# A change to a kernel

A Trainium2 kernel in Tile. Each change is traced through the code before it is run; then its result is given, and at the end why.

## The inputs

From the reference program:

~~~python
D_MODEL = 1024
BATCH = 1
SEQ = 512
DEPTH = 2
GRID_W = 64
CTX_LEN = 256
N_MIXERS = 2
N_GLA_LAYERS = (DEPTH + 1) // 2
N_MLA_LAYERS = DEPTH // 2
EPS = 1e-6
GLA_HEADS = 4
GLA_DK = D_MODEL // 2 // GLA_HEADS
GLA_DV = D_MODEL // GLA_HEADS
GLA_GATE_RANK = 16
GLA_GATE_NORMALIZER = 16.0
GLA_CHUNK = 64
GLA_IN = 2 * GLA_HEADS * GLA_DK + 2 * GLA_HEADS * GLA_DV
MLA_HEADS = 8
MLA_NOPE = 128
MLA_ROPE = 64
MLA_QK = MLA_NOPE + MLA_ROPE
MLA_V = 128
MLA_Q_RANK = 384
MLA_KV_RANK = 256
MLA_DOWN = MLA_Q_RANK + MLA_KV_RANK + MLA_ROPE
ROPE_THETA = 10000.0
ROPE_FREQS = MLA_ROPE // 4
Q_BLOCK = 128
D_FF = 2816
CONV_W = 3
kernel_name = 'hybrid_gla_mla_convffn_prefix_dit'
~~~

The reference program's inputs, by name, type and shape:

~~~text
x: float32 [1, 512, 1024]
c: float32 [1, 1024]
ctx: float32 [1, 256, 1024]
c_ctx: float32 [1024]
w_ada: float32 [2, 1024, 6144]
b_ada: float32 [2, 6144]
norm_mix: float32 [2, 1024]
norm_ffn: float32 [2, 1024]
gla_w_in: float32 [1, 1024, 3072]
gla_gate_w1: float32 [1, 2, 1024, 16]
gla_gate_w2: float32 [1, 2, 16, 512]
gla_gate_b: float32 [1, 2, 512]
gla_out_norm: float32 [1, 256]
gla_w_out: float32 [1, 1024, 1024]
mla_w_down: float32 [1, 1024, 704]
mla_q_lora_norm: float32 [1, 384]
mla_kv_lora_norm: float32 [1, 256]
mla_w_uq: float32 [1, 384, 1536]
mla_w_ukv: float32 [1, 256, 2048]
mla_q_norm: float32 [1, 192]
mla_k_norm: float32 [1, 192]
mla_w_out: float32 [1, 1024, 1024]
ffn_w_up: float32 [2, 1024, 5632]
ffn_conv_w: float32 [2, 3, 5632]
ffn_conv_b: float32 [2, 5632]
ffn_w_down: float32 [2, 2816, 1024]
~~~

## The kernel

This version passes the check below. Parts that the changes do not touch are left out, as marked.

~~~python
import math
from contextlib import ExitStack, contextmanager
import concourse.bass as bass
import concourse.tile as tile
from concourse import mybir
F32 = mybir.dt.float32
F32R = mybir.dt.float32r
BF16 = mybir.dt.bfloat16
I32 = mybir.dt.int32
AF = mybir.ActivationFunctionType
ALU = mybir.AluOpType
AX = mybir.AxisListType
PSUM = bass.MemoryType.PSUM
DRAM = bass.MemoryType.DRAM
P = 128
D = 1024
KT = 8
L = 512
C = 256
T = L + C
EPS = 1e-6
NF = 22
GROUPS = ((0, 2), (2, 4), (6, 4), (10, 4), (14, 4), (18, 4))
LAT = (0, L)
CTX = (L, T)
NPE = 2
# ... lines 27 to 38 left out
NV = V_C + 16
K_ID = 0
# ... lines 41 to 54 stand in the diff
def run_all(g):
    for _ in g:
        pass
class Net:
    def __init__(self, tc, a):
# ... lines 60 to 72 stand in the diff
                o += [("wuq", 0, 0), ("wuq", 0, 1)]
                o += [("wmd", n) for n in (3, 4, 5)]
                o += [("wukv", 0), ("wukv", 1)]
# ... lines 76 to 82 stand in the diff
                        o += [("wup", layer, x[0]), ("wup", layer, NF + x[0])]
# ... lines 84 to 90 stand in the diff
        f0, gs = GROUPS[gi]
        ups = [("up", i) for i in range(f0, f0 + gs)]
        downs = [("down", *GROUPS[gi - 1], c) for c in range(4)] if gi else []
        if gi == len(GROUPS) - 1:
# ... lines 95 to 100 left out
    def source(self, key):
        a, (name, *x) = self.a, key
        if name == "wdn":
            layer, f0, gs, c = x
            return a["wdn"][layer, c, :, f0 : f0 + gs].rearrange("p f n -> p (f n)"), gs * 256
        if name == "wuq":
            hp, half = x
            return (a["wuq"][hp, :, :768], 768) if half == 0 else (a["wuq"][hp, :, 768:], 384)
        if name == "womh":
# ... lines 110 to 135 stand in the diff
    def stage(self, name="ws"):
        return self.WS.tile([P, 1024], F32, tag="ws", name=name)
    def mm3(self, out, wh, wl, xh, xl, first, last):
        mm = self.nc.tensor.matmul
        mm(out, wh, xh, start=first, stop=False)
        mm(out, wh, xl, start=False, stop=False)
        mm(out, wl, xh, start=False, stop=last)
    def G(self, name):
        return self.ps.tile([P, 1024], F32, tag="G", name=name, bufs=self.banks["G"])
    def m(self, name, tag="m"):
        return self.ps.tile([P, 512], F32, tag=tag, name=name, bufs=self.banks[tag])
    @contextmanager
    def phase(self, name, bufs, **banks):
        tc = self.tc
        with tc.tile_pool(name="ws" + name, bufs=bufs, reuse_waits="tile") as self.WS:
            with tc.tile_pool(name="ps" + name, bufs=1, space=PSUM, reuse_waits="tile") as self.ps:
                self.banks = banks
                yield
    def lin(self, w, H, segs, done, nk=KT, k0=0, cols=None):
        G = self.G("G")
        for lo, hi in segs:
            for k in range(nk):
                ks = slice(k * P, (k + 1) * P) if cols is None else cols(k)
                x, y = H[0][k0 + k][:, lo:hi], H[1][k0 + k][:, lo:hi]
                self.mm3(G[:, lo:hi], w[0][:, ks], w[1][:, ks], x, y, k == 0, k == nk - 1)
# ... lines 161 to 175 stand in the diff
            else:
                nc.gpsimd.tensor_tensor(wa, wa, self.cb[:, c], op=ALU.mult)
                nc.scalar.activation(wa, wa, AF.Identity, accum_out=col)
    def ada_bias(self, layer, chunk, conds):
        nc = self.nc
        for c in conds:
            m = self.mod[layer][:, c, chunk * 8 : chunk * 8 + 8]
            b = V_BADA[layer] + chunk * 8
            nc.vector.tensor_tensor(m, m, self.vec[:, b : b + 8], op=ALU.add)
    def ada_chunk(self, layer, ch, conds=(0, 1)):
        for nt in range(8):
            self.ada(layer, ch, nt, conds)
            yield 1.0
        self.ada_bias(layer, ch, conds)
    def gain(self, layer, which, conds):
        nc = self.nc
        v = (V_NM, V_NF)[which][layer]
        out = self.const.tile([P, 2, KT], F32, name=f"gain{layer}{which}", tag=f"gain{layer}{which}")
        ch = 1 + 3 * which
        for c in conds:
            nc.vector.scalar_tensor_tensor(
                out[:, c], self.mod[layer][:, c, ch * 8 : ch * 8 + 8], 1.0, self.vec[:, v : v + 8], op0=ALU.add, op1=ALU.mult
            )
        return out
    def rstd(self, out, ss, inv_n):
        nc = self.nc
        nc.vector.tensor_scalar(out, ss, inv_n, EPS, op0=ALU.mult, op1=ALU.add)
        n = out.shape[-1]
        nc.gpsimd.tensor_tensor(out, out, self.mhalf[:, :n], op=ALU.pow)
    def colsum(self, sq, nt, name):
        ps = self.m(name)
        for j in range(nt):
            self.nc.tensor.matmul(ps[:, j : j + 1], sq[:, j * P : (j + 1) * P], self.ones[:, 0:1], start=True, stop=True)
        return ps
    def row_scale(self, pool, acc, nt, rows):
        nc = self.nc
        ps = self.colsum(acc, nt, "ssq")
# ... lines 213 to 219 stand in the diff
        nc = self.nc
        if first:
            nc.scalar.activation(acc[:, :n], x, AF.Square)
        else:
            sq = pool.tile([P, L], F32, tag="nsq", name="nsq", bufs=1)
            nc.scalar.activation(sq[:, :n], x, AF.Square)
            nc.vector.tensor_tensor(acc[:, :n], acc[:, :n], sq[:, :n], op=ALU.add)
    def new_H(self):
        return [[self.H.tile([P, T], F32R, tag=t, name=t) for _ in range(KT)] for t in ("hh", "hl")]
    def norm_seg(self, pool, X, layer, which, cond, seg, g, H):
        nc = self.nc
        lo, hi = seg
        n = hi - lo
        acc = pool.tile([P, L], F32, tag="nacc", name="nacc", bufs=1)
        for k in range(KT):
            self.sumsq(pool, acc, X[k][:, lo:hi], k == 0, n)
        rows = self.m("rows")
        self.row_scale(pool, acc, n // P, rows)
        rb = pool.tile([P, L], F32, tag="nrb", name="nrb", bufs=1)
        nc.scalar.copy(rb[:, :n], rows[:, :n])
        for k in range(KT):
            y = pool.tile([P, L], F32, tag="ny", name="ny", bufs=2)
            nc.vector.tensor_tensor(y[:, :n], X[k][:, lo:hi], rb[:, :n], op=ALU.mult)
            sh = 3 * which * 8 + k
            nc.scalar.activation(
                y[:, :n], y[:, :n], AF.Identity, bias=self.mod[layer][:, cond, sh : sh + 1], scale=g[:, cond, k : k + 1]
            )
            self.split(H[0][k][:, lo:hi], H[1][k][:, lo:hi], y[:, :n])
    def setup(self, ctx):
        tc, nc, a = self.tc, self.nc, self.a
        self.const = ctx.enter_context(tc.tile_pool(name="const", bufs=1))
        self.W = ctx.enter_context(tc.tile_pool(name="W", bufs=3))
        self.dram = ctx.enter_context(tc.tile_pool(name="dram", bufs=1, space=DRAM))
        cst = self.const
        self.vec = cst.tile([P, NV], F32, name="vec")
        self.kon = cst.tile([P, NK], F32, name="kon")
        self.mod = [cst.tile([P, 2, 48], F32, name=f"mod{i}") for i in range(2)]
        self.ones = cst.tile([P, P], F32, name="ones")
        self.mhalf = cst.tile([P, 16], F32, name="mhalf")
        nc.vector.memset(self.ones, 1.0)
        nc.vector.memset(self.mhalf, -0.5)
        self.ident = self.kon[:, K_ID : K_ID + P]
# ... lines 262 to 298 stand in the diff
                nc.scalar.activation(acc, X[k], AF.Square)
            else:
                sq = st.tile([P, T], F32, tag="sq", name="sq", bufs=2)
                nc.scalar.activation(sq, X[k], AF.Square)
                nc.vector.tensor_tensor(acc, acc, sq, op=ALU.add)
        G = self.G("Grb")
# ... lines 305 to 315 stand in the diff
        mu = [self.m("mu") for _ in range(2)]
        outs = [(Gq[:, :L], Gq[:, L:T]), (Gk[:, :L], Gk[:, L:T]), (mr[0], mr[1][:, :C]), (mu[0][:96], mu[1][:96, :C])]
        w = [(w[i][0], w[i][1], P) for i in range(3)] + [(g1[0], g1[1], 96)]
        gain = st.tile([P, 2, KT], F32, name="gain00")
# ... lines 320 to 326 stand in the diff
                nc.vector.tensor_scalar(m, m, self.vec[:, b : b + 1], None, op0=ALU.add)
            v = V_NM[0] + k
            nc.vector.tensor_scalar(
                gain[:, :, k], self.mod[0][:, :, 8 + k], 1.0, self.vec[:, v : v + 1], op0=ALU.add, op1=ALU.mult
            )
            y = st.tile([P, T], F32, tag="y", name="y", bufs=2)
            nc.vector.tensor_tensor(y, X[k], rb, op=ALU.mult)
            for c, (lo, hi) in enumerate((LAT, CTX)):
                nc.scalar.activation(
                    y[:, lo:hi], y[:, lo:hi], AF.Identity, bias=self.mod[0][:, c, k : k + 1], scale=gain[:, c, k : k + 1]
                )
            self.split(H[0][k], H[1][k], y)
# ... lines 339 to 343 left out
    def gla(self, og_stack):
# ... lines 345 to 347 left out
        st = stp.enter_context(tc.tile_pool(name="start", bufs=1))
        H, (Gq, Gk, mr, mu) = self.start(st)
        stp.close()
        self.Hc = H
        ogp = og_stack.enter_context(tc.tile_pool(name="og", bufs=1, side="right", reuse_waits="tile"))
        with ExitStack() as ctx:
            g = self.g = ctx.enter_context(tc.tile_pool(name="gla", bufs=1, reuse_waits="tile"))
# ... lines 355 to 368 left out
            og = [ogp.tile([P, 2, T], F32, tag=f"og{h}", name=f"og{h}") for h in range(4)]
# ... lines 370 to 460 left out
    def values(self, s, hd):
        nc, H = self.nc, self.Hc
        wv = [self.get(("wv", hd, 0)), self.get(("wv", hd, 1))]
        v = s["v"] = self.g.tile([P, 6, 256], F32, tag="v", name="v", bufs=2)
        for t in range(6):
            if t % 2 == 0:
                pair = self.m("vps", "v")
            ps = pair[:, t % 2 * 256 : (t % 2 + 1) * 256]
            for k in range(KT):
                wh, wl = (w[:, (k % 4) * 256 : (k % 4 + 1) * 256] for w in wv[k // 4])
# ... lines 471 to 475 left out
    def core(self, s, hd, out, late=False):
# ... lines 477 to 482 left out
        for d in range(2):
            kt = g.tile([P, 6, P], F32, tag=f"KT{d}", name=f"KT{d}", bufs=1)
# ... lines 485 to 491 left out
        def scores(b):
            ps = self.m("scp")
            for d in range(2):
                nc.tensor.matmul(ps[:, d * P : (d + 1) * P], K[d][:, blk[b]], Q[d][:, blk[b]], start=True, stop=True)
            A = At[:, b]
            nc.vector.tensor_tensor(A, ps[:, P : 2 * P], self.kon[:, K_DIAG2 : K_DIAG2 + P], op=ALU.mult)
            nc.vector.copy_predicated(A, self.kon[:, K_UP : K_UP + P].bitcast(I32), ps[:, :P])
# ... lines 499 to 520 left out
        ss = g.tile([P, 6], F32, tag="ss", name="ss", bufs=1)
# ... lines 522 to 539 left out
        for i in range(2):
# ... lines 541 to 543 left out
            for lo, hi in (LAT, CTX):
# ... lines 545 to 552 left out
                yield 0.11 * (hi - lo) / P
    def gla_out(self, og, npool):
        nc, a = self.nc, self.a
        O = self.new_H()
        for k in range(KT):
            self.split(O[0][k], O[1][k], og[k // 2][:, k % 2])
        X = []
        for n in range(KT):
# ... lines 561 to 573 stand in the diff
        for lo, hi in segs:
            col = chunk * 8 + n
            c = 1 if lo >= L else 0
            self.nc.vector.scalar_tensor_tensor(
                x[:, lo:hi], G[:, lo:hi], self.mod[layer][:, c, col : col + 1], x[:, lo:hi], op0=ALU.mult, op1=ALU.add
            )
    def ffn(self, X, H, layer, segs, first, extra, last):
        tc, nc, a = self.tc, self.nc, self.a
        n = segs[-1][1]
# ... lines 583 to 588 stand in the diff
                        i = x[0]
                        store[i] = self.ffn_up(f, H, layer, segs, i, first if i == 0 else None)
                        extra(i)
# ... lines 592 to 601 stand in the diff
        z = [f.tile([P, n], F32, tag=f"z{half}", name=f"z{half}", bufs=2) for half in range(2)]
        ws = [self.get(("wup", layer, half * NF + i)) for half in range(2)] if first else None
        if first:
            Gs = [self.G("Gu") for _ in range(2)]
            off = L - first[0][1]
            for lo, hi in first:
                for k in range(KT):
                    ks = slice(k * P, (k + 1) * P)
                    for w, G in zip(ws, Gs):
                        x, y = H[0][k][:, lo:hi], H[1][k][:, lo:hi]
                        self.mm3(G[:, off + lo : off + hi], w[0][:, ks], w[1][:, ks], x, y, k == 0, k == KT - 1)
            for half in range(2):
# ... lines 614 to 622 left out
        self.split(ph, pl, z[0])
        return ph, pl
    def conv(self, zt, G, layer, j, segs):
        nc = self.nc
        n = segs[-1][1]
        cw = [self.vec[:, V_CW + (layer * 3 + w) * 44 + j : V_CW + (layer * 3 + w) * 44 + j + 1] for w in range(3)]
        cb = self.vec[:, V_CB + layer * 44 + j : V_CB + layer * 44 + j + 1]
        nc.scalar.activation(zt, G[:, :n], AF.Identity, bias=cb, scale=cw[1])
        for lo, hi in segs:
            nc.vector.scalar_tensor_tensor(
                zt[:, lo + 1 : hi], G[:, lo : hi - 1], cw[0], zt[:, lo + 1 : hi], op0=ALU.mult, op1=ALU.add
            )
# ... lines 635 to 642 stand in the diff
            cols = lambda k: slice(k * 256 + i * P, k * 256 + (i + 1) * P)
            run_all(self.lin(w, O, segs, lambda G: self.residual(X[n], G, layer, 5, n, segs), nk=gs, cols=cols))
# ... lines 645 to 667 left out
    def compress(self, p, q, H, which, tiles, segs, whole, first=False):
        nc = self.nc
        v0 = V_QL if which == "q" else V_KVL
        st = self.cst.setdefault(which, dict(h={}, l={}))
        if "acc" not in st:
            st["acc"] = q.tile([P, whole], F32, tag="cacc" + which, name="cacc", bufs=1)
        def take(i, G, segs):
            lo, hi = segs[0][0], segs[-1][1]
            if i not in st["h"]:
                st["h"][i] = p.tile([P, whole], F32R, name=f"c{which}h{i}", tag=f"c{which}h{i}")
                st["l"][i] = p.tile([P, whole], F32R, name=f"c{which}l{i}", tag=f"c{which}l{i}")
            gv = self.vec[:, v0 + i : v0 + i + 1]
            self.sumsq(q, st["acc"][:, lo:hi], G[:, lo:hi], i == 0, hi - lo)
            ch, cl = st["h"][i][:, lo:hi], st["l"][i][:, lo:hi]
# ... lines 682 to 684 left out
        ws = [self.get(("wmd", n0 + i)) for i in tiles[:2]] if first else []
# ... lines 686 to 696 left out
    def low_rank_scale(self, p, which, n, lo, hi):
# ... lines 698 to 702 left out
        nt = (hi - lo) // P
        rs, r2 = (r[k + which][:, lo // P : hi // P] for k in ("r", "r2"))
        ps = self.colsum(self.cst[which]["acc"][:, lo:hi], nt, "css")
        self.rstd(rs, ps[:, :nt], 1.0 / n)
        nc.vector.tensor_tensor(r2, rs, rs, op=ALU.mult)
    def mla_down(self, X, H, g, p, pq, q, npool):
# ... lines 709 to 714 left out
        kt = q.tile([P, 6, 64], F32, name="kt")
# ... lines 716 to 728 left out
        self.pre = "m"
        run_all(self.mla_uq(q, 0))
        self.pre = "pre"
# ... lines 732 to 735 left out
        sq = q.tile([P, 6, 64], F32, name="ksq")
        nc.scalar.activation(sq, kt, AF.Square)
        ss = q.tile([P, 6], F32, name="kss")
        nc.vector.tensor_reduce(ss, sq, axis=AX.X, op=ALU.add)
        rk = q.tile([P, 6], F32, name="krs")
        self.rstd(rk, ss, 1.0 / 64)
        nc.vector.tensor_tensor(kt, kt, rk.unsqueeze(2).broadcast_to([P, 6, 64]), op=ALU.mult)
        kr = q.tile([P, 6, 2, 64], F32, name="krr")
# ... lines 744 to 768 left out
    def mla_uq(self, p, hp):
        nc, r = self.nc, self.rr
        w = [self.get(("wuq", hp, i)) for i in range(2)]
        qr = self.qr = self.mq.tile([P, 4, 2, 192], F32, tag="qr", name="qr", bufs=1)
        for t in range(4):
            ps = self.m("uq", self.pre)
            ts = slice(t * P, (t + 1) * P)
            for k in range(3):
                ch, cl = r["cq"][k]
                wh, wl = (x[:, (k % 2) * 384 : (k % 2 + 1) * 384] for x in w[k // 2])
                self.mm3(ps[:, :384], ch[:, ts], cl[:, ts], wh, wl, k == 0, k == 2)
            nc.scalar.copy(qr[:, t].rearrange("p h f -> p (h f)"), ps[:, :384])
            yield 1.46
        q8 = qr.rearrange("p t h f -> p (t h) f")
# ... lines 783 to 789 stand in the diff
            nc.vector.tensor_reduce(s8[:, 1, i4], sq[:, :, 128:], axis=AX.X, op=ALU.add)
        nc.vector.tensor_scalar(s8[:, 0], s8[:, 0], 1.0 / 128, None, op0=ALU.mult)
        nc.vector.tensor_scalar(s8[:, 1], s8[:, 1], 1.0 / 64, None, op0=ALU.mult)
        self.head_rstd([ss[:, c] for c in range(2)], ss.rearrange("p c t h -> p (c t h)"), "q", 4, 2)
        nc.vector.tensor_tensor(q8[:, :, :128], q8[:, :, :128], s8[:, 0].unsqueeze(2).broadcast_to([P, 8, 128]), op=ALU.mult)
        nc.vector.tensor_tensor(q8[:, :, 128:], q8[:, :, 128:], s8[:, 1].unsqueeze(2).broadcast_to([P, 8, 64]), op=ALU.mult)
    def head_rstd(self, parts, flat, name, nt, nh):
        nc, r = self.nc, self.rr
        r2 = r["r2" + name][:, :nt].unsqueeze(2).broadcast_to([P, nt, nh])
        rr = r["r" + name][:, :nt].unsqueeze(2).broadcast_to([P, nt, nh])
        for s in parts:
            nc.vector.tensor_tensor(s, s, r2, op=ALU.mult)
        nc.vector.tensor_scalar(flat, flat, EPS, None, op0=ALU.add)
        nc.gpsimd.tensor_tensor(flat, flat, self.mhalf[:, : flat.shape[-1]], op=ALU.pow)
        for s in parts:
            nc.vector.tensor_tensor(s, s, rr, op=ALU.mult)
# ... lines 806 to 812 stand in the diff
            ts = slice(t * P, (t + 1) * P)
# ... lines 814 to 832 stand in the diff
    def mla_rope(self, p, hd, out):
        qp = out["qp"] = p.tile([P, 4, 2, 64], F32, tag="qp", name="qp", bufs=1)
        out["qr"] = self.qr
        self.rotate(p, qp, self.qr[:, :, hd % 2, 128:], self.rr["tq"], 4, "q")
    def mla_qT(self, p, hd, out):
# ... lines 838 to 840 left out
        ps = self.m("qt", "pre")
# ... lines 842 to 845 left out
        nc.scalar.activation(qh, ps, AF.Copy, scale=gq)
        nc.vector.scalar_tensor_tensor(ql, ps, gq, qh.bitcast(F32), op0=ALU.mult, op1=ALU.subtract)
        out["q"] = qh, ql
        yield 0.44
    def mla_qpT(self, p, out):
        nc, qp = self.nc, out["qp"]
        ps = self.m("qpt", "pre")
# ... lines 853 to 855 left out
        nc.scalar.copy(qe, ps)
        nc.vector.tensor_tensor(qe[64:], ps[64:], qe[64:].bitcast(F32), op=ALU.subtract)
        out["q"] += (qe,)
        yield 0.44
    def mla_kT(self, p, out):
        nc, kr = self.nc, out["kr"]
        gk = self.vec[:, V_KN : V_KN + 1]
        kh = p.tile([P, T], F32R, tag="kh", name="kh", bufs=2)
        kl = p.tile([P, T], F32R, tag="kl", name="kl", bufs=2)
        for lo, hi in (LAT, CTX):
            ps = self.m("kt", "pre")
            for t in range(lo // P, hi // P):
                nc.tensor.transpose(ps[:, t * P - lo : (t + 1) * P - lo], kr[:, t], self.ident)
            n = hi - lo
            nc.scalar.activation(kh[:, lo:hi], ps[:, :n], AF.Copy, scale=gk)
            nc.vector.scalar_tensor_tensor(kl[:, lo:hi], ps[:, :n], gk, kh[:, lo:hi].bitcast(F32), op0=ALU.mult, op1=ALU.subtract)
            yield 0.11 * n / P
        out["k"] = kh, kl
    def mla_scores(self, p, t, hd, Ps):
# ... lines 875 to 880 left out
        ts = slice(t * P, (t + 1) * P)
        G = self.G("Gs")
        for lo, hi in (LAT, CTX):
            o = G[:, lo:hi]
            self.mm3(o, qh[:, ts], ql[:, ts], kh[:, lo:hi], kl[:, lo:hi], True, False)
            mm(o, qe[:, ts], kph[:, lo:hi], start=False, stop=False)
            mm(o, qe[:64, ts], kpl[:, lo:hi], start=False, stop=True)
# ... lines 888 to 894 stand in the diff
        Ps[t] = pr
    def mla_av(self, p, half, hd, Ps, O):
        nc = self.nc
        po = self.m("av", "av")
        V = hd["V"]
        def pv(j, pt):
            for i in range(2):
                s = 2 * j + i
                self.mm3(po[:, :256], V[s][0], V[s][1], pt[0][:, i * 256 : (i + 1) * 256], pt[1][:, i * 256 : (i + 1) * 256], s == 0, s == 5)
        prev = None
        for j in range(3):
            ps = self.m("pt", "pt")
            for i in range(2):
                for t in range(2):
                    s = 2 * j + i
                    x = Ps[2 * half + t][:, s * P : (s + 1) * P]
                    nc.tensor.transpose(ps[:, (2 * i + t) * P : (2 * i + t + 1) * P], x, self.ident)
# ... lines 912 to 922 stand in the diff
        yield 0.65
    def mla_heads(self, mp, O, out_a):
        hs = [dict() for _ in range(8)]
        Ps = {}
        def scores(u):
            h, half = divmod(u, 2)
            for t in (2 * half, 2 * half + 1):
                self.mla_scores(mp, t, hs[h], Ps.setdefault(h, {}))
                yield 1.62
        def av(u):
            h, half = divmod(u, 2)
            yield from self.mla_av(mp, half, hs[h], Ps[h], (O[0][h], O[1][h]))
        def turn(h):
            self.mla_rope(mp, h, hs[h])
            yield 0.0
        kv = lambda h: self.mla_kv(mp, h, hs[h])
        kT = lambda h: self.mla_kT(mp, hs[h])
# ... lines 940 to 973 stand in the diff
            self.setup(ctx)
            xspill = self.dram.tile([P, KT, L], F32, name="xspill")
            self.H = ctx.enter_context(tc.tile_pool(name="H", bufs=8, side="right"))
            adas = ctx.enter_context(ExitStack())
            self.adap = adas.enter_context(tc.tile_pool(name="ada", bufs=1, side="right"))
            self.cb = self.adap.tile([P, 2, D], F32, name="cb")
            self.junk = self.adap.tile([P, D], BF16, name="junk")
            og_stack = ctx.enter_context(ExitStack())
            with self.phase("0", 6, G=2, v=1, m=3):
                og = self.gla(og_stack)
            ph = ctx.enter_context(ExitStack())
            ph.enter_context(self.phase("1", 4, G=3, m=2))
# ... lines 986 to 1005 stand in the diff
            mqs = mst.enter_context(ExitStack())
            mq = mqs.enter_context(tc.tile_pool(name="mq", bufs=1, side="right", reuse_waits="tile"))
            with tc.tile_pool(name="md", bufs=1, reuse_waits="tile") as q:
                finish = self.mla_down(X, H, g, mc, mq, q, npool)
                for n in range(KT):
                    nc.gpsimd.dma_start(xspill[:, n], X[n][:, :L])
                finish()
            ph.close()
            Ot = self.new_H()
# ... lines 1015 to 1041 stand in the diff
            for n in range(KT):
                nc.sync.dma_start(out[:, n], X[n])
# ... lines 1044 to 1063 left out
def kernel(**inputs):
# ... lines 1065 to 1099 left out
    wk = i["w_ada"][0].reshape(8, 128, 6, 8, 128)[:, :, :2, :NPE]
    arrays["wadk"] = wk.transpose(3, 2, 1, 0, 4).reshape(NPE, 2, 128, 1024)
    win = i["gla_w_in"][0]
    arrays["win"] = _tiles(win, np)
    arrays["wv"] = win[:, 1024:2048].reshape(2, 4, 128, 4, 256).transpose(3, 0, 2, 1, 4).reshape(4, 2, 128, 1024)
    w1 = i["gla_gate_w1"][0].transpose(1, 0, 2).reshape(8, 128, 32).transpose(1, 0, 2)
    arrays["gw1"] = np.tile(w1, (1, 1, 3)).reshape(128, 768)
# ... lines 1107 to 1110 left out
    arrays["wog"] = _tiles(i["gla_w_out"][0], np)
# ... lines 1112 to 1130 left out
~~~

## The check

Each version is built for the chip and then run in the instruction-level simulator with its race detector on. The run must end, and the outputs must be finite and agree with the reference within bounds. A version can fail by a data race, a semaphore race, a deadlock, NaN or inf, wrong values, a read of memory that it has not written, or a refusal by the build. The simulator fills memory that was never written with NaN and refuses most reads of bytes that still belong to an earlier tile. Tile gives a tile its slot at its first write; tiles of one tag take their slots in the order in which the code first writes them, while other ready work may be reordered; a deadlock over slots is found when the kernel is built. The race detector takes semaphore waits and drains, with what follows from them, as order. Queue order serves between TensorE's matmuls and transposes, except in the row-tile case below; on another engine it does not order a compute instruction's write after an earlier compute instruction's read, whatever the distance. It also counts as data races, when nothing orders them, two engines on one PSUM bank and 32-partition quadrant, reads included; two matmuls from different row tiles of one tiling mode into one bank and quadrant; and two Pool instructions in which different Q7 cores both read or both write the same 16 partitions, the cores being counted from each operand's start partition. A wait on an engine's compute instruction covers its earlier compute instructions. Most reads of SBUF or PSUM bytes last written under another tensor's name are refused, padding included.

## Change 1, to the kernel above

~~~diff
--- before.py
+++ after.py
@@ -41,14 +41,35 @@
 K_DIAG2 = 128
 K_UP = 256
 NK = 384
-def weave(*streams):
-    live = [[g, total, 0.0] for g, total in streams]
+WPT = 0
+WIN = 0
+AV0 = 1.3
+PR0 = 0.0
+OA = 6.0
+def weave(*streams, window=0.0):
+    live = [[g, total, sum(start), 0.0] for g, total, *start in streams]
+    now = 0.0
     while live:
-        s = min(live, key=lambda x: x[2] / x[1])
+        low = min(x[2] for x in live)
+        near = [x for x in live if x[2] <= low + window]
+        now = max(now, min(x[3] for x in near))
+        s = next(x for x in near if x[3] <= now)
         try:
-            s[2] += next(s[0])
+            step = next(s[0])
+            cost, wait, *part = step if isinstance(step, tuple) else (step, 0.0)
+            s[2] += part[0] if part else cost / s[1]
+            now += cost
+            s[3] = now + wait
         except StopIteration:
             live.remove(s)
+def paced(units):
+    for g, total in units:
+        left = 1.0
+        for step in g:
+            cost, wait = step if isinstance(step, tuple) else (step, 0.0)
+            left -= cost / total
+            yield cost, wait, cost / total
+        yield 0.0, 0.0, left
 def seq(*gens):
     for g in gens:
         yield from g
@@ -60,13 +81,14 @@
         self.tc, self.nc, self.a = tc, tc.nc, a
         self.flip = 0
         self.wsrc, self.wnext, self.wgot = self.weight_order(), 0, []
+        self.hold, self.held = {}, 0
     def weight_order(self):
         o = [("win", 0), ("win", 4), ("win", 16), ("wv", 0, 0), ("wv", 0, 1), ("win", 17)]
         o += [("win", 1), ("win", 5), ("wv", 1, 0), ("wv", 1, 1)]
         o += [("win", 18), ("win", 19), ("win", 2), ("win", 6), ("wv", 2, 0), ("wv", 2, 1)]
         o += [("win", 3), ("win", 7), ("wv", 3, 0), ("wv", 3, 1)]
         o += [("win", 20), ("win", 21), ("win", 22), ("win", 23)]
-        o += [("wog", n) for n in range(8)] * 2
+        o += [("wog", n) for n in range(8)]
         for layer in range(2):
             if layer == 1:
                 o += [("wmd", n) for n in (0, 1, 2, 3, 4, 5)]
@@ -76,7 +98,7 @@
                 for h in range(1, 8, 2):
                     if h < 7:
                         o += [("wuq", h // 2 + 1, 0), ("wuq", h // 2 + 1, 1), ("wukv", h + 1), ("wukv", h + 2)]
-                o += [("womh", 0, n) for n in range(4)] + [("womh", 1, n) for n in range(4)] * 2
+                o += [("womh", 0, n) for n in range(4)] + [("womh", 1, n) for n in range(4)]
             for gi, (f0, gs) in enumerate(GROUPS):
                 for kind, *x in self.ffn_order(gi):
                     if kind == "up":
@@ -84,7 +106,7 @@
                     else:
                         o += [("wdn", layer, *x)]
             f0, gs = GROUPS[-1]
-            o += [("wdn", layer, f0, gs, c) for c in range(4)] * (2 - layer)
+            o += [("wdn", layer, f0, gs, c) for c in range(4)]
         return o
     @staticmethod
     def ffn_order(gi):
@@ -110,26 +132,29 @@
             half, n = x
             return a["womh"][half, n], 1024
         return a[name][tuple(x)], 512 if name == "wukv" else 1024
-    def get(self, key, ahead=2):
-        while len(self.wgot) <= ahead and self.wnext < len(self.wsrc):
+    def ahead(self, n):
+        while len(self.wgot) < n and self.wnext < len(self.wsrc):
             k = self.wsrc[self.wnext]
             self.wnext += 1
-            self.wgot.append((k, self.weight(*self.source(k))))
+            self.wgot.append((k, self.weight(*self.source(k), self.hold.get(k))))
+    def get(self, key, ahead=2):
+        self.ahead(ahead + 1)
         k, w = self.wgot.pop(0)
         assert k == key, (k, key)
         return w
-    def get_half(self, half, n):
-        if n % 2 == 0:
-            self.pair = self.get(("womh", half, n // 2))
-        return self.pair
     def split(self, hi, lo, src):
         nc = self.nc
         nc.scalar.copy(hi, src)
         nc.vector.tensor_tensor(lo, src, hi.bitcast(F32), op=ALU.subtract)
-    def weight(self, src, n=1024):
+    def weight(self, src, n=1024, pool=None):
         ws = self.stage()
-        wh = self.W.tile([P, 1024], F32R, tag="wh", name="wh")
-        wl = self.W.tile([P, 1024], F32R, tag="wl", name="wl")
+        if pool is None:
+            wh = self.W.tile([P, 1024], F32R, tag="wh", name="wh")
+            wl = self.W.tile([P, 1024], F32R, tag="wl", name="wl")
+        else:
+            self.held += 1
+            wh = pool.tile([P, 1024], F32R, name=f"keep_h{self.held}")
+            wl = pool.tile([P, 1024], F32R, name=f"keep_l{self.held}")
         self.nc.sync.dma_start(ws[:, :n], src)
         self.split(wh[:, :n], wl[:, :n], ws[:, :n])
         return wh, wl
@@ -161,15 +186,14 @@
                 if k % 2 or k == nk - 1:
                     yield 6 * (hi - lo) / 2400.0
         done(G)
-    def ada(self, layer, chunk, nt, conds, wa=None):
-        nc = self.nc
-        if wa is None:
-            wa = self.stage("wa")
+    def ada(self, layer, chunk, nt, conds, dve=None):
+        nc = self.nc
+        wa = self.stage("wa")
         nc.sync.dma_start(wa, self.a["wada"][layer, chunk * 8 + nt])
         self.flip ^= len(conds) == 1
         for c in conds:
             col = self.mod[layer][:, c, chunk * 8 + nt : chunk * 8 + nt + 1]
-            if self.flip or len(conds) == 2 and c == 0:
+            if c in dve if dve else self.flip or len(conds) == 2 and c == 0:
                 nc.vector.tensor_tensor_reduce(
                     out=self.junk, in0=wa, in1=self.cb[:, c], op0=ALU.mult, op1=ALU.add, scale=1.0, scalar=0.0, accum_out=col
                 )
@@ -213,7 +237,7 @@
         r = pool.tile([P, 8], F32, tag="nr", name="nr", bufs=2)
         self.rstd(r[:, :nt], ps[:, :nt], 1.0 / D)
         for j in range(nt):
-            dg = pool.tile([P, P], F32, tag="ndg", name="ndg", bufs=2)
+            dg = pool.tile([P, P], F32, tag="ndg", name="ndg", bufs=4)
             nc.vector.tensor_scalar(dg, self.ident, r[:, j : j + 1], None, op0=ALU.mult)
             nc.tensor.matmul(rows[:, j * P : (j + 1) * P], self.ones, dg, start=True, stop=True)
     def sumsq(self, pool, acc, x, first, n):
@@ -262,37 +286,28 @@
     def start(self, st):
         tc, nc, a = self.tc, self.nc, self.a
         nc.sync.dma_start(self.vec, a["vec"])
-        crow = st.tile([1, 2 * D], F32, name="crow")
-        nc.sync.dma_start(crow, a["crow"])
-        wk = []
-        for nt in range(NPE):
-            wk.append([st.tile([P, D], F32, name=f"wk{nt}{ch}", tag="wa", bufs=6) for ch in range(2)])
-            if nt == 0:
-                for ch in (1, 0):
-                    nc.sync.dma_start(wk[nt][ch], a["wadk"][nt, ch])
+        crow = [self.stage("crow")[0:1] for _ in range(2)]
+        for c in range(2):
+            nc.sync.dma_start(crow[c], a["crow"][:, c * D : (c + 1) * D])
         X = []
         for k in range(KT):
             x = st.tile([P, T], F32, name=f"x{k}")
             nc.sync.dma_start(x, a["xT"][:, k])
             X.append(x)
-        for nt in range(1, NPE):
+        nc.sync.dma_start(self.kon, a["kon"])
+        wk = []
+        for nt in range(NPE):
+            wk.append([self.stage("wk") for ch in range(2)])
             for ch in (1, 0):
                 nc.sync.dma_start(wk[nt][ch], a["wadk"][nt, ch])
-        nc.sync.dma_start(self.kon, a["kon"])
         cT = st.tile([P, KT, 2], F32, name="cT")
         nc.scalar.activation(cT.rearrange("p k c -> p (k c)"), self.vec[:, V_C : V_C + 16], AF.Silu)
         for c in range(2):
             G = self.G("Gcb")
             for j in range(2):
                 s = slice(j * 512, (j + 1) * 512)
-                nc.tensor.matmul(G[:, s], self.ones[0:1, :], crow[0:1, c * D + j * 512 : c * D + (j + 1) * 512], start=True, stop=True)
+                nc.tensor.matmul(G[:, s], self.ones[0:1, :], crow[c][:, s], start=True, stop=True)
             nc.scalar.activation(self.cb[:, c], G, AF.Silu)
-        for nt in range(NPE):
-            for ch in (1, 0):
-                ps = self.m("adp")
-                for k in range(KT):
-                    nc.tensor.matmul(ps[:, :2], wk[nt][ch][:, k * P : (k + 1) * P], cT[:, k], start=k == 0, stop=k == KT - 1)
-                nc.vector.tensor_copy(self.mod[0][:, :, ch * 8 + nt], ps[:, :2])
         acc = st.tile([P, T], F32, name="sacc")
         for k in range(KT):
             if k == 0:
@@ -305,11 +320,16 @@
         self.row_scale(st, acc, 6, G)
         rb = st.tile([P, T], F32, name="rb")
         nc.scalar.copy(rb, G[:, :T])
-        g1s = st.tile([P, 768], F32, name="g1s")
-        nc.sync.dma_start(g1s, a["gw1"])
-        g1 = [st.tile([P, 768], F32R, name=f"g1{t}") for t in "hl"]
-        self.split(g1[0], g1[1], g1s)
-        w = [self.get(k) for k in (("win", 0), ("win", 4), ("win", 16))]
+        for nt in range(NPE):
+            for ch in (1, 0):
+                ps = self.m("adp")
+                for k in range(KT):
+                    nc.tensor.matmul(ps[:, :2], wk[nt][ch][:, k * P : (k + 1) * P], cT[:, k], start=k == 0, stop=k == KT - 1)
+                nc.vector.tensor_copy(self.mod[0][:, :, ch * 8 + nt], ps[:, :2])
+        g1 = self.weight(a["gw1"], 768, st)
+        first = [("win", 0), ("win", 4), ("win", 16)]
+        self.hold = {k: st for k in first}
+        w = [self.get(k, ahead=0) for k in first]
         H = self.new_H()
         Gq, Gk = self.G("Gq"), self.G("Gk")
         mr = [self.m("mr", "v"), self.m("mr")]
@@ -320,7 +340,7 @@
         for k in range(KT):
             if k >= NPE:
                 for ch in (1, 0):
-                    self.ada(0, ch, k, (0, 1), st.tile([P, D], F32, name="wa", tag="wa", bufs=6))
+                    self.ada(0, ch, k, (0, 1), dve=(0, 1) if ch and k % 2 else (0,))
             for ch in (0, 1):
                 m = self.mod[0][:, :, ch * 8 + k]
                 b = V_BADA[0] + ch * 8 + k
@@ -561,13 +581,17 @@
             x = self.X.tile([P, T], F32, tag=f"x{n}", name=f"x{n}")
             nc.sync.dma_start(x, a["xT"][:, n])
             X.append(x)
-        for seg in (LAT, CTX):
-            for n in range(KT):
-                run_all(self.lin(self.get(("wog", n)), O, (seg,), lambda G: self.residual(X[n], G, 0, 2, n, (seg,))))
-            if seg == LAT:
-                g = self.gain(0, 1, (0, 1))
-                H = self.new_H()
-                self.norm_seg(npool, X, 0, 1, 0, LAT, g, H)
+        done = lambda n, seg: lambda G: self.residual(X[n], G, 0, 2, n, (seg,))
+        ws = []
+        for n in range(KT):
+            ws.append(self.get(("wog", n), ahead=min(2, 7 - n)))
+            run_all(self.lin(ws[n], O, (LAT,), done(n, LAT)))
+        g = self.gain(0, 1, (0, 1))
+        H = self.new_H()
+        self.norm_seg(npool, X, 0, 1, 0, LAT, g, H)
+        for n in range(KT):
+            run_all(self.lin(ws[n], O, (CTX,), done(n, CTX)))
+            self.ahead(min(n + 1, 3))
         self.norm_seg(npool, X, 0, 1, 1, CTX, g, H)
         return X, H
     def residual(self, x, G, layer, chunk, n, segs):
@@ -583,6 +607,8 @@
         with ExitStack() as ctx:
             f = ctx.enter_context(tc.tile_pool(name=f"ffn{layer}", bufs=1, reuse_waits="tile"))
             store = {}
+            if len(last) > 1:
+                self.hold = {("wdn", layer, *GROUPS[-1], 0): f}
             for gi in range(len(GROUPS)):
                 for kind, *x in self.ffn_order(gi):
                     if kind == "up":
@@ -592,10 +618,18 @@
                     else:
                         self.ffn_down(X, layer, segs, *x, store)
             f0, gs = GROUPS[-1]
-            for seg in last:
+            if len(last) == 1:
                 for c in range(4):
-                    self.ffn_down(X, layer, (seg,), f0, gs, c, store)
-                yield seg
+                    self.ffn_down(X, layer, last, f0, gs, c, store)
+                return
+            ws = []
+            for c in range(4):
+                ws.append(self.get(("wdn", layer, f0, gs, c), ahead=min(2, 3 - c)))
+                self.ffn_down(X, layer, last[:1], f0, gs, c, store, ws[c])
+            yield
+            for i, c in enumerate((1, 2, 3, 0)):
+                self.ffn_down(X, layer, last[1:], f0, gs, c, store, ws[c])
+                self.ahead(min(i + 1, 3))
     def ffn_up(self, f, H, layer, segs, i, first):
         nc = self.nc
         n = segs[-1][1]
@@ -635,8 +669,8 @@
             nc.vector.scalar_tensor_tensor(
                 zt[:, lo : hi - 1], G[:, lo + 1 : hi], cw[2], zt[:, lo : hi - 1], op0=ALU.mult, op1=ALU.add
             )
-    def ffn_down(self, X, layer, segs, f0, gs, c, store):
-        w = self.get(("wdn", layer, f0, gs, c))
+    def ffn_down(self, X, layer, segs, f0, gs, c, store, w=None):
+        w = w or self.get(("wdn", layer, f0, gs, c))
         O = [[store[i][j] for i in range(f0, f0 + gs)] for j in range(2)]
         for i in range(2):
             n = c * 2 + i
@@ -783,7 +817,7 @@
         ss = p.tile([P, 2, 4, 2], F32, tag="qss", name="qss", bufs=2)
         s8 = ss.rearrange("p c t h -> p c (t h)")
         for i in range(2):
-            sq = p.tile([P, 4, 192], F32, tag="P", name="qsq", bufs=5)
+            sq = p.tile([P, 4, 192], F32, tag="sq", name="qsq", bufs=1)
             i4 = slice(4 * i, 4 * i + 4)
             nc.scalar.activation(sq, q8[:, i4], AF.Square)
             nc.vector.tensor_reduce(s8[:, 0, i4], sq[:, :, :128], axis=AX.X, op=ALU.add)
@@ -806,7 +840,9 @@
     def mla_kv(self, p, hd, out):
         nc, r = self.nc, self.rr
         wh, wl = self.get(("wukv", hd))
-        kr = out["kr"] = p.tile([P, 6, 128], F32, tag="kr", name="kr", bufs=1)
+        kr = out["kr"] = p.tile([P, 6, 128], F32, tag="kr", name="kr", bufs=2)
+        ss = p.tile([P, 6, 1], F32, tag="kss2", name="kss2", bufs=2)
+        junk = p.tile([P, 128], BF16, tag="junk", name="junk", bufs=1)
         V = out["V"] = []
         for t in range(6):
             ps = self.m("ukv", "pre")
@@ -814,19 +850,16 @@
             for k in range(2):
                 ch, cl = r["ckv"][k]
                 self.mm3(ps[:, :256], ch[:, ts], cl[:, ts], wh[:, k * 256 : (k + 1) * 256], wl[:, k * 256 : (k + 1) * 256], k == 0, k == 1)
-            nc.vector.tensor_copy(kr[:, t], ps[:, :128])
-            vh = p.tile([P, P], F32R, tag="vh", name="vh", bufs=12)
-            vl = p.tile([P, P], F32R, tag="vl", name="vl", bufs=12)
+            nc.scalar.copy(kr[:, t], ps[:, :128])
+            nc.scalar.activation(junk, ps[:, :128], AF.Square, accum_out=ss[:, t])
+            vh = p.tile([P, P], F32R, tag="vh", name="vh", bufs=18)
+            vl = p.tile([P, P], F32R, tag="vl", name="vl", bufs=18)
             rs = r["rkv"][:, t : t + 1]
             nc.scalar.activation(vh, ps[:, 128:256], AF.Copy, scale=rs)
             nc.vector.scalar_tensor_tensor(vl, ps[:, 128:256], rs, vh.bitcast(F32), op0=ALU.mult, op1=ALU.subtract)
             V.append((vh, vl))
             yield 0.65
-        sq = p.tile([P, 6, 128], F32, tag="P", name="ksq2", bufs=5)
-        nc.scalar.activation(sq, kr, AF.Square)
-        ss = p.tile([P, 6, 1], F32, tag="kss2", name="kss2", bufs=2)
         s6 = ss.rearrange("p t h -> p (t h)")
-        nc.vector.tensor_reduce(s6, sq, axis=AX.X, op=ALU.add)
         nc.vector.tensor_scalar(s6, s6, 1.0 / 128, None, op0=ALU.mult)
         self.head_rstd([ss], s6, "kv", 6, 1)
         nc.vector.tensor_tensor(kr, kr, s6.unsqueeze(2).broadcast_to([P, 6, 128]), op=ALU.mult)
@@ -888,7 +921,7 @@
         st = p.tile([P, 4], F32, tag="st", name="st", bufs=6)
         nc.vector.tensor_reduce(st[:, 0:1], G[:, :T], axis=AX.X, op=ALU.max, negate=True)
         nc.vector.tensor_scalar(st[:, 1:2], st[:, 0:1], scale, None, op0=ALU.mult)
-        pr = p.tile([P, T], F32, tag="P", name="pr", bufs=5)
+        pr = p.tile([P, T], F32, tag="P", name="pr", bufs=4)
         nc.scalar.activation(pr, G[:, :T], AF.Exp, bias=st[:, 1:2], scale=scale, accum_out=st[:, 2:3])
         nc.vector.reciprocal(st[:, 3:4], st[:, 2:3])
         nc.vector.tensor_scalar(pr, pr, st[:, 3:4], None, op0=ALU.mult)
@@ -912,11 +945,12 @@
             ph = p.tile([P, L], F32R, tag="pth", name="pth", bufs=2)
             pl = p.tile([P, L], F32R, tag="ptl", name="ptl", bufs=2)
             self.split(ph, pl, ps)
-            yield 0.44
+            yield 0.44, WPT
             if prev:
                 pv(*prev)
                 yield 0.65
             prev = (j, (ph, pl))
+        yield 0.0, WPT
         pv(*prev)
         cs = slice(half * 256, (half + 1) * 256)
         self.split(O[0][:, cs], O[1][:, cs], po[:, :256])
@@ -940,34 +974,25 @@
         qT = lambda h: self.mla_qT(mp, h, hs[h])
         qpT = lambda h: self.mla_qpT(mp, hs[h])
         uq = lambda h: self.mla_uq(mp, h // 2)
-        run_all(seq(turn(0), kv(0), qT(0), qpT(0), kT(0)))
-        for u in range(17):
+        run_all(seq(kv(0), turn(0), qT(0), qpT(0), kv(1), kT(0)))
+        def prepare(u):
             h = u // 2 + 1
-            streams = []
-            if u > 0:
-                streams.append((av(u - 1), 3.5))
-            if u < 16:
-                streams.append((scores(u), 3.3))
             if h < 8:
                 if u % 2 == 0:
-                    streams.append((kv(h), 4.0))
-                elif h % 2:
-                    steps = [turn(h), qT(h), qpT(h), kT(h)] + ([uq(h + 1)] if h < 7 else [])
-                    streams.append((seq(*steps), 7.5))
+                    yield from seq(turn(h), qT(h), qpT(h))
+                    if h % 2 and h < 7:
+                        yield from uq(h + 1)
                 else:
-                    streams.append((seq(turn(h), kT(h), qT(h), qpT(h)), 1.6))
-            elif u >= 14:
-                if u == 14:
-                    filler = out_a()
-                streams.append((self.some(filler, 9.0 if u < 16 else 99.0), 9.0))
-            weave(*streams)
-    @staticmethod
-    def some(g, cost):
-        for c in g:
-            cost -= c
-            yield c
-            if cost <= 0:
-                return
+                    yield from kT(h)
+                    if h < 7:
+                        yield from kv(h + 1)
+        total = lambda u: (1.0 + 5.9 * (u % 4 == 0) if u % 2 == 0 else 4.6)
+        weave(
+            (paced((av(u), 3.25) for u in range(16)), 1.0, AV0),
+            (paced((scores(u), 3.25) for u in range(16)), 1.0),
+            (seq(paced((prepare(u), total(u)) for u in range(13)), paced([(seq(prepare(13), out_a()), OA)])), 1.0, PR0),
+            window=WIN,
+        )
     def run(self, out):
         tc, nc, a = self.tc, self.nc, self.a
         with ExitStack() as ctx:
@@ -986,20 +1011,21 @@
             Xst = ph.enter_context(ExitStack())
             self.X = Xst.enter_context(tc.tile_pool(name="X", bufs=1, reuse_waits="tile"))
             npool = Xst.enter_context(tc.tile_pool(name="norm0", bufs=1, reuse_waits="tile"))
-            X, H = self.gla_out(og, npool)
+            with tc.tile_pool(name="wog", bufs=1, reuse_waits="tile") as wp:
+                self.hold = {("wog", n): wp for n in range(3, 8)}
+                X, H = self.gla_out(og, npool)
             og_stack.close()
             jobs = [(ch, nt) for ch in (1, 0, 2, 4, 3, 5) for nt in range(8)]
             def extra(i):
-                for ch, nt in jobs[i * 48 // 18 : (i + 1) * 48 // 18]:
+                for ch, nt in jobs[max(i - 2, 0) * 3 : max(i - 1, 0) * 3]:
                     self.ada(1, ch, nt, (0, 1) if ch < 2 else (0,))
                 if i == 18:
                     for ch in range(6):
                         self.ada_bias(1, ch, (0, 1) if ch < 2 else (0,))
-            for seg in self.ffn(X, H, 0, (LAT, CTX), (LAT, CTX), extra, (LAT, CTX)):
-                if seg == LAT:
-                    g = self.gain(1, 0, (0, 1))
-                    H = self.new_H()
-                    self.norm_seg(npool, X, 1, 0, 0, LAT, g, H)
+            for _ in self.ffn(X, H, 0, (LAT, CTX), (LAT, CTX), extra, (LAT, CTX)):
+                g = self.gain(1, 0, (0, 1))
+                H = self.new_H()
+                self.norm_seg(npool, X, 1, 0, 0, LAT, g, H)
             adas.close()
             mst = ctx.enter_context(ExitStack())
             mc = mst.enter_context(tc.tile_pool(name="mc", bufs=1, side="right", reuse_waits="tile"))
@@ -1015,27 +1041,35 @@
             O = [[o[:, :L] for o in os] for os in Ot]
             X = []
             halves = ((0, C), (C, L))
-            def product(half, seg):
-                for n in range(KT):
-                    w = self.get_half(half, n)
-                    cols = lambda k: slice((n % 2) * 512 + k * P, (n % 2) * 512 + (k + 1) * P)
+            def product(half, seg, c, w):
+                for i in range(2):
+                    n = 2 * c + i
+                    cols = lambda k: slice(i * 512 + k * P, i * 512 + (k + 1) * P)
                     yield from self.lin(w, O, (seg,), lambda G: self.residual(X[n], G, 1, 2, n, (seg,)), nk=4, k0=4 * half, cols=cols)
             def out_a():
                 mqs.close()
                 xp = mst.enter_context(tc.tile_pool(name="X1", bufs=1, side="right", reuse_waits="tile"))
+                self.hold = {("womh", 1, 0): xp}
                 for n in range(KT):
                     x = xp.tile([P, L], F32, name=f"y{n}")
                     nc.sync.dma_start(x, xspill[:, n])
                     X.append(x)
-                yield from product(0, LAT)
+                for c in range(4):
+                    yield from product(0, LAT, c, self.get(("womh", 0, c)))
             with self.phase("2", 3, G=2, pt=1, av=1, pre=2), tc.tile_pool(name="mp", bufs=1, reuse_waits="tile") as mp:
-                self.mla_heads(mp, O, out_a)
+                with tc.manual_schedule(engines={mybir.EngineType.PE}):
+                    self.mla_heads(mp, O, out_a)
             with self.phase("3", 4, G=3, m=2), tc.tile_pool(name="norm1", bufs=1, reuse_waits="tile") as npool:
                 g = self.gain(1, 1, (0,))
-                run_all(product(1, halves[0]))
+                ws = []
+                for c in range(4):
+                    ws.append(self.get(("womh", 1, c), ahead=min(2, 3 - c)))
+                    run_all(product(1, halves[0], c, ws[c]))
                 H = self.new_H()
                 self.norm_seg(npool, X, 1, 1, 0, halves[0], g, H)
-                run_all(product(1, halves[1]))
+                for i, c in enumerate((1, 2, 3, 0)):
+                    run_all(product(1, halves[1], c, ws[c]))
+                    self.ahead(min(i + 1, 3))
                 self.norm_seg(npool, X, 1, 1, 0, halves[1], g, H)
                 for _ in self.ffn(X, H, 1, (LAT,), halves, lambda i: None, (LAT,)):
                     pass
~~~

### Trace

1. Hunks in diff order.
- `weave`/`paced`: weaving by position, with start offsets.
- `weight_order`: repeats of `wog`, `womh 1` and the last `wdn` removed.
- `ahead`, `get`, `weight`: prefetch count, `hold` pools, tiles `keep_h/l`.
- `ada`: `wa` always from tag `ws`; optional `dve`.
- `row_scale`: `ndg` 2 to 4 slots.
- `start`: `crow` and `wk` move to `ws`; `adp` matmuls move later; `g1` and three `win` weights go to `st`.
- `gla_out`, `ffn`, `ffn_down`: weights kept across segments.
- `mla_uq`, `mla_kv`, `mla_scores`: tags `sq`, `kr` (2), `junk`, `vh`/`vl` (18), `P` (4).
- `mla_av`, `mla_heads`: tuple yields, three streams.
- `run`: pool `wog`, new `extra`, `product` per `c`, `manual_schedule` for PE.

2. `weave`. `for g, total, *start` gives position `sum(start)`: 1.3 for av, 0 for the others. With `window=0`, `near` holds the lowest streams; `now` is raised to their smallest ready time, so `next(...)` finds one. `paced` yields three values and `cost, wait, *part` takes them. In `mla_heads` the bare yields of the other generators pass through `paced`, which handles both forms. No empty `next`.

3. `start`. Are there enough `ws` slots? Phase 0 has 6: two `crow`, four `wk`. The seventh stage tile (`gw1`) waits for `crow[0]`, read by the `Gcb` matmul, which needs only `ones`. Three `win` stages and 12 `wa` tiles follow, each released by earlier-coded readers. `crow[c][:, s]` reads row 0 only, which the DMA writes. `kon` is loaded before `row_scale` uses `ident`. `g1` is 1024 wide with 768 written; the source is 768 wide and the matmul lines are partly left out. PSUM tag `m` (3): `ssq`, four `adp`, then `mr[1]` and two `mu`; all earlier ones are evacuated first.

4. `c in dve if dve else ...` parses as `(c in dve) if dve`. For `(0,)`, DVE reads `wa` for c=0, then Pool multiplies `wa` in place for c=1. For `(0, 1)` both go to DVE. `cb` is written before the loop. Every `mod` column for k≥2 is written before its bias add.

5. Weight order, attention part: printed order gives wuq0, wukv0, wukv1, wuq1, wukv2, wukv3, wuq2, wukv4, wukv5, wuq3, wukv6, wukv7. The new gets: `kv(0)`, `kv(1)`; u=0 `uq(2)`; u=1 `kv(2)`; u=3 `kv(3)`; u=4 `uq(4)`; u=5, 7 `kv(4)`, `kv(5)`; u=8 `uq(6)`; u=9, 11 `kv(6)`, `kv(7)`. The assert holds.

6. `gla_out`. wog 0 and 1 are prefetched before `hold` is set; neither key is in it. wog 2 takes the third W slot, and 3..7 go to `wp`. At n=7 `ahead=0`, so no further tile claims W. In the CTX loop, after `ws[0]` is used, `ahead(1)` claims its slot; after n=1, 2; after n=2, 3. Each slot's last reader precedes its new writer in code. H's first write still waits for O's CTX readers; those do not depend on H, and PE is not under manual order here.

7. `ffn`. Key `("wdn", 0, 18, 4, 0)` equals the tuple in `wsrc`; it goes to `f`. c=1,2,3 fill W. The CTX order 1,2,3,0 frees a W slot before each `ahead`. Layer 1 has `len(last) == 1` and returns; the function is still a generator. `extra`: i=2 takes jobs 0..2, i=17 takes 45..47, i=18 only the biases. All 48 are covered before `gain(1, 0)`.

8. PE in code order: can a slot wait for a later PE instruction? `vh`: 18 slots, three heads. `kv(h+1)` starts at position 2h−1+0.66/4.6 = 2h−0.857. Its V[0] replaces head h−2's, last read by `pv(0)` of `av(2h-3)`, at 2h−3+1.3+0.88/3.25 = 2h−1.43. V[4], V[5] are last read by the final `pv`, at 2h−1.7+0.806 = 2h−0.894, and replaced at t=4, 0.565 after the start. Readers come first.

9. `P`, 4 slots: tile 2u+4 is written at position u+2; tile 2u is last transposed in `av(u)` at u+1.3+1.53/3.25 = u+1.77. Readers first. `kr`: `kv(h+1)` follows `kT(h)`, so two slots cover `kv(0)`, `kv(1)`, `kT(0)`. `kh`: `kT(h)` at 2h−1 follows the scores of head h−2, issued by 2h−2.5. `qr`: `uq(h+1)` follows `turn(h)` and `qT(h)`. The slot count of `qh` is on a left-out line; the scores of head h−2 precede `qT(h)` at 2h−2.

10. Python dictionaries: `out["k"]` is set at 2h−0.857, read at 2h; `q` is complete within `prepare(2h-2)`; `Ps[h][t]` is set by u+0.5, read from u+1.3. No missing key.

11. PSUM. `G` has two slots. A `lin` of `out_a` holds one across its middle yield, moving 1.28/6 = 0.213; scores step 0.498, so at most one `Gs` falls between. `pre` tiles are opened and evacuated within one step on the printed lines. One `po` is open at a time. Phase 2 uses 4+1+1+2 = 8 banks.

12. `out_a` starts after `prepare(13)`; `mqs.close()` then follows the last `turn`, `qT` and `kv`. `product(0, ...)` reads O heads 0..3, written by `av(7)`, finished near 9.3. `hold` is set before womh (1, 0) is fetched, at the get of (0, 2). Phase 3: c=0 sits in `xp`, 1,2,3 in W; order 1,2,3,0 as in step 7.

13. New operands. `junk` BF16 is an SBUF output of ACT with an fp32 `accum_out=ss[:, t]`, [P,1]; all six columns are written before the DVE scale. ACT may read PSUM. `kr[:, t]` moves to ACT, also legal. `qsq` in tag `sq` with one slot: both reduces of trip 0 precede trip 1.

14. Space. `mp` grows: `vh`/`vl` +6144, `kr` +3072, `sq` +3072, `P` −3072, `junk` 256; X1 gains 8192, `ffn0` 8192, `wp` 40960. Totals need left-out tiles, so no exact sum can be formed. `start` shrinks: −24576 (`wa`) −8192 −3072 against +24576, +2048 and +1024 (`ndg`).

15. Weighing: no printed line shows a fault. The riskiest new access is the `vh` slot reuse under fixed PE order; the positions of step 8 close it, every reader preceding the replacing write in code. The remaining risk is space in `ffn0`, `wog` or phase 2, where the build would refuse. The forecast is a pass.

Verdict before the run: it passes the check (chance of passing: 77 in 100).

### Result

The version passed the check.

## Why change 1 passed

A near version deadlocked:

~~~text
DeadlockException: Deadlock detected!
Tile ws_3552 (needed by I-3555, InstDMACopy from kernel.py::137) is waiting for a slot of tag 'ws' (without tag= or offset=, a tile's tag is its name) of pool 'ws1' (bufs=4); all of that tag's slots are held by ws_3241, ws_3273, ws_3488, ws_3520.
Tile wh_3242 (needed by I-3245, InstTensorCopy from kernel.py::126) is waiting for a slot of tag 'wh' (without tag= or offset=, a tile's tag is its name) of pool 'W' (bufs=3); all of that tag's slots are held by wh_2848, wh_2938, wh_3210.
If the tiles on a line above must be live at the same time, raise bufs= for their tag or give some of them another tag.
[cut]
~~~

From that version to this one (the hunks that bear on the fault; 10 others are left out):

~~~diff
--- before.py
+++ after.py
@@ -569,7 +590,7 @@
         H = self.new_H()
         self.norm_seg(npool, X, 0, 1, 0, LAT, g, H)
-        for i, n in enumerate((5, 6, 7, 0, 1, 2, 3, 4)):
+        for n in range(KT):
             run_all(self.lin(ws[n], O, (CTX,), done(n, CTX)))
-            self.ahead(min(i + 1, 3))
+            self.ahead(min(n + 1, 3))
         self.norm_seg(npool, X, 0, 1, 1, CTX, g, H)
         return X, H
@@ -1001,5 +1013,5 @@
             npool = Xst.enter_context(tc.tile_pool(name="norm0", bufs=1, reuse_waits="tile"))
             with tc.tile_pool(name="wog", bufs=1, reuse_waits="tile") as wp:
-                self.hold = {("wog", n): wp for n in range(5)}
+                self.hold = {("wog", n): wp for n in range(3, 8)}
                 X, H = self.gla_out(og, npool)
             og_stack.close()
~~~

The place most easily broken is `gla_out`, where one fetch of each `wog` must serve both the LAT and the CTX pass. W has three slots. The last `get` before it, for `("win", 23)`, runs with ahead=2, so wog 0 and 1 are fetched into W before `self.hold` is set. The line `self.hold = {("wog", n): wp for n in range(3, 8)}` then leaves only wog 2 for the third W slot and puts 3 to 7 into `wp`. No LAT matmul waits for a W slot that a CTX matmul must free. The CTX pass runs `for n in range(KT)`, so 0, 1 and 2 give up their slots first, in step with `self.ahead(min(n + 1, 3))`.

The near version held `range(5)`. That missed 0 and 1, already in W, so wog 5 took the third slot and wog 6 needed a fourth. The slot of wog 0 frees only after its CTX product, coded after all of LAT.

The message fits: likely wh_2848, wh_2938 and wh_3210 are wog 0, 1 and 5, wh_3242 is wog 6, and ws_3241 is its stage tile, holding one of four `ws1` slots. The message gives ids, not weight names. The deciding rule comes from the message and the check's text: a tile waits for a slot of its tag, and tiles of one tag are first written in code order.

On a chip. No chip run of this version is shown, and a pass in the simulator leaves that open.

The trace in hindsight. The forecast was right. Step 6 decided it: wog 0 and 1 are fetched before `hold`, wog 2 takes the last W slot, and 3 to 7 go to `wp`. Step 15 ranks the `vh` reuse above this place, although the near run broke here. Step 11 is false in "holds one across its middle yield": `done(G)` follows the loop, so G is held across both yields, at k=1 and k=3, moving 2 × 0.213 = 0.427. That is still below 0.498, so its count of one `Gs` stands. The pass settles the space doubt of steps 14 and 15 and the PE order under `manual_schedule`. The slot count of `qh` (step 9), the `pre` tiles (step 11) and the totals (step 14) rested partly on left-out lines.

To carry over. When weights are kept across two passes, list which were already prefetched into the shared pool before the hold was set, and count those with the unheld rest against its slots.
